# A change to a kernel

A Trainium2 kernel in raw Bass. Each change is traced through the code before it is run; then its result is given, and at the end why.

## The inputs

From the reference program:

~~~python
D_MODEL = 1024
BATCH = 1
SEQ = 128
DEPTH = 1
DEC_BATCH = 1
DEC_SEQ = 512
PAST_LEN = 128
GRID_W = 64
POS_BASE = 10000.0
N_DIR = 2
CONV_W = 4
LN_EPS = 1e-5
RMS_EPS = 1e-6
H_A = 4
DK_A = 128
DV_A = 128
QK_A = H_A * DK_A
W_A = H_A * DV_A
QKV_A = 2 * QK_A + W_A
CHUNK_A = 64
W_B = 512
NB_B = 4
BW_B = W_B // NB_B
LRU_C = 8.0
H_C = 4
DK_C = 128
DV_C = 128
QK_C = H_C * DK_C
W_C = H_C * DV_C
CHUNK_C = 64
N_GROUPS = 4
E_PER_GROUP = 8
N_EXPERTS = N_GROUPS * E_PER_GROUP
TOP_K = 2
D_EXPERT = 256
DN_ALPHA = (2 * DEPTH) ** 0.25
DN_BETA = (8 * DEPTH) ** -0.25
IN_SIZES = (QKV_A, W_B, W_A, N_DIR * H_A, N_DIR * H_A, W_B, QK_C, QK_C, W_C, W_C, N_DIR * H_C, N_DIR * H_C, 3 * D_MODEL)
N_IN = sum(IN_SIZES)
kernel_name = 'hybrid_bidir_deltanet_rglru_mlstm_hmoe_step'
~~~

The reference program's inputs, by name, type and shape:

~~~text
x_prompt: float32 [1, 128, 1024]
x_sample: float32 [1, 512, 1024]
state_delta: float32 [1, 1, 2, 4, 128, 128]
state_lru: float32 [1, 1, 2, 512]
state_mlstm_C: float32 [1, 1, 2, 4, 128, 128]
state_mlstm_n: float32 [1, 1, 2, 4, 128]
state_mlstm_m: float32 [1, 1, 2, 4]
c: float32 [1, 1024]
c_ctx: float32 [1024]
w_mod: float32 [1, 1024, 6144]
b_mod: float32 [1, 6144]
w_in: float32 [1, 1024, 8224]
conv_a: float32 [1, 4, 1536]
delta_a_log: float32 [1, 2, 4]
delta_dt_bias: float32 [1, 2, 4]
delta_norm: float32 [1, 128]
conv_b_w: float32 [1, 4, 512]
conv_b_b: float32 [1, 512]
lru_wa: float32 [1, 2, 4, 128, 128]
lru_ba: float32 [1, 2, 512]
lru_wx: float32 [1, 2, 4, 128, 128]
lru_bx: float32 [1, 2, 512]
lru_lambda: float32 [1, 2, 512]
mlstm_bi: float32 [1, 2, 4]
mlstm_bf: float32 [1, 2, 4]
mlstm_norm: float32 [1, 512]
w_pa: float32 [1, 512, 1024]
w_pb: float32 [1, 512, 1024]
w_pc: float32 [1, 512, 1024]
w_out: float32 [1, 1024, 1024]
ln1_g: float32 [1, 1024]
ln1_b: float32 [1, 1024]
ln2_g: float32 [1, 1024]
ln2_b: float32 [1, 1024]
w_rg: float32 [1, 1024, 4]
b_rg: float32 [1, 4]
w_re: float32 [1, 1024, 32]
b_re: float32 [1, 32]
w_e1: float32 [1, 32, 1024, 256]
w_e3: float32 [1, 32, 1024, 256]
w_e2: float32 [1, 32, 256, 1024]
~~~

## The kernel

This version passes the check below. Parts that the changes do not touch are left out, as marked.

~~~python
import math
import concourse.bass as bass
from concourse import mybir
F32 = mybir.dt.float32
I32 = mybir.dt.int32
ALU = mybir.AluOpType
ACT = mybir.ActivationFunctionType
AX = mybir.AxisListType.X
P = 128
D = 1024
KD = D // P
T_CTX, T_LAT = 128, 512
T = T_CTX + T_LAT
NT = T // P
H = 4
HD = 128
# ... lines 17 to 19 left out
NE = NG * EPG
DE = 256
# ... lines 22 to 25 left out
C_ID, C_TRI, C_ONE, C_NEG, C_SU, C_IOTA, C_COL = 0, 128, 384, 512, 768, 896, 1536
SPREAD = (lambda r: r, lambda r: r ^ 8, lambda r: 15 - r, lambda r: (7 - r) % 16)
ROW_AT = [16 * (p // 16) + SPREAD[p // 32](p % 16) for p in range(128)]
C_TOK1, C_TOKP = C_COL + 8, C_COL + 16
C_SEL = C_COL + 24
N_CONST = C_COL + 32
# ... lines 32 to 46 left out
class Steps:
    def __init__(self, nc, name, labels):
        self.sem = nc.alloc_semaphore(name)
        self.at = {x: n + 1 for n, x in enumerate(labels)}
        self.n, self.count = 0, len(labels)
        assert len(self.at) == len(labels), name
    def step(self, *label):
        self.n += 1
        assert self.at[label] == self.n, (label, self.at[label], self.n)
        return self.sem
    def after(self, *label):
        return self.at[label]
class LoopSteps(Steps):
    def credit(self, e):
        e.sem_inc(self.sem, self.count)
    def turn(self):
        self.n = 0
    def after(self, *label, turn):
        return (turn + 1) * self.count + self.at[label]
def program(nc, A, O, stop=99):
    cursor = [0]
    def sb(name, shape, dt=F32):
        n = 4
        for s in shape[1:]:
            n *= s
        off = cursor[0]
        cursor[0] = off + (n + 31) // 32 * 32
        assert cursor[0] <= 229344, (name, cursor[0])
        return nc.alloc_sbuf_tensor_at(name, list(shape), dt, offset=off)
    cursor[0] = (nc.sbuf_base + 63) // 64 * 64
    bank = [nc.alloc_psum_tensor(f"bank{i}", [P, 512], F32) for i in range(8)]
    def bc(ap, *shape):
        return ap.to_broadcast(list(shape))
    def heads(ap, n=HD):
        return ap.rearrange("p (h i) -> p h i", h=H)
    cst = sb("cst", [P, N_CONST])
# ... lines 83 to 97 left out
    ones = cst[:, C_ONE:C_ONE + P]
# ... lines 99 to 155 left out
    with nc.Block("ln1", no_gpsimd_drain=True) as block:
        @block.sync
        def _(sp):
            sp.dma_start(cond_in[:], A["cond"]).then_inc(got_cst, 16)
            sp.dma_start(vec[:], A["vecs"]).then_inc(got_cst, 16)
            sp.dma_start(cst[:, 0:P], A["consts"][:, 0:P]).then_inc(got_cst, 16)
            sp.dma_start(cst[:, C_COL:], A["consts"][:, C_COL:]).then_inc(got_cst, 16)
            for t in range(NT):
                sp.dma_start(x_sb[:, t, :], A["xs"][(t - 1) * P:t * P, :] if t else A["xp"]).then_inc(got_x[t], 16)
                if t == 0:
                    sp.dma_start(pos_c[:], A["pos"][0:P, D // 2:]).then_inc(got_pos, 16)
                    sp.dma_start(pos_r[:], A["pos"][:, 0:D // 2].rearrange("(t p) d -> p t d", p=P)).then_inc(got_pos, 16)
# ... lines 168 to 175 left out
            sp.dma_start(cst[:, P:C_COL], A["consts"][:, P:C_COL]).then_inc(got_lev, 16)
# ... lines 177 to 201 left out
        def _(dve):
# ... lines 203 to 207 left out
            for t in range(NT):
# ... lines 209 to 218 left out
                dve.wait_ge(vs.sem, vs.after("stat1", t))
# ... lines 220 to 366 left out
    with nc.Block("proj1", no_gpsimd_drain=True) as block:
# ... lines 368 to 542 left out
        def _(dve):
# ... lines 544 to 557 left out
            dve.tensor_tensor(spx[:, 0:40].rearrange("p (t s) -> p t s", s=8), smg[:, :, 8:16],
                              bc(row[:, R_DT:R_DT + 8].unsqueeze(1), P, NT, 8), ALU.add).then_inc(v1.step("sm", 1), 1)
            dve.tensor_tensor(spx[:, 40:80].rearrange("p (t s) -> p t s", s=8), smg[:, :, 24:32],
                              bc(row[:, R_BF:R_BF + 8].unsqueeze(1), P, NT, 8), ALU.add).then_inc(v1.step("sm", 2), 1)
            dve.tensor_tensor(smg[:, :, 16:24], smg[:, :, 16:24],
                              bc(row[:, R_BI:R_BI + 8].unsqueeze(1), P, NT, 8), ALU.add).then_inc(v1.step("sm", 3), 1)
# ... lines 564 to 570 left out
            dve.scalar_tensor_tensor(smg[:, :, 8:16], spx[:, 0:40].rearrange("p (t s) -> p t s", s=8), -1.0,
                                     bc(ea[:].unsqueeze(1), P, NT, 8), ALU.mult, ALU.mult).then_inc(v1.step("sm", 7), 1)
# ... lines 573 to 608 left out
            def unit(u):
# ... lines 610 to 677 left out
    def two(name, w=H * HD):
# ... lines 679 to 746 left out
    def both(*names):
# ... lines 748 to 775 left out
    for g in range(NT):
        more = g + 1 < NT
# ... lines 778 to 800 left out
    with nc.Block("delta", no_gpsimd_drain=True) as block:
# ... lines 802 to 874 left out
        def _(pe):
# ... lines 876 to 917 left out
            pe.matmul(bank[7][:, 120:160], ones, smg[:, :, 24:32], start=True, stop=True).then_inc(p3.step("gcs"), 1)
# ... lines 919 to 1034 left out
            for g in range(NT):
                more = g + 1 < NT
# ... lines 1037 to 1091 left out
            def square_sum(t):
# ... lines 1093 to 1098 left out
                pe.matmul(r_bank(n % 2)[:, :], ones, osq[:, t, :], start=True, stop=True).then_inc(p3.step("rms", t), 1)
# ... lines 1100 to 1115 left out
        def _(act):
# ... lines 1117 to 1213 left out
            for g in range(NT):
                more = g + 1 < NT
# ... lines 1216 to 1269 left out
        def _(dve):
# ... lines 1271 to 1276 left out
            for d in range(2):
                dve.tensor_tensor(aa[:, d, :, :], smg[:, :, 16 + 4 * d:20 + 4 * d], fc[:, 20 * d:20 * d + 20].rearrange("p (t h) -> p t h", h=H),
                                  ALU.subtract).then_inc(v3.step("a", d), 1)
            for d in range(2):
                dve.tensor_tensor(gx[:, 120 + 20 * d:140 + 20 * d].rearrange("p (t h) -> p t h", h=H),
                                  gx[:, 80:120].rearrange("p (t e) -> p t e", e=8)[:, :, 4 * d:4 * d + 4],
                                  gx[:, 40 + 20 * d:60 + 20 * d].rearrange("p (t h) -> p t h", h=H), ALU.subtract).then_inc(v3.step("diff", d), 1)
# ... lines 1284 to 1378 left out
            for g in range(NT):
                more = g + 1 < NT
# ... lines 1381 to 1522 left out
    def wide(d):
# ... lines 1524 to 1528 left out
    with nc.Block("mlstm", no_gpsimd_drain=True) as block:
# ... lines 1530 to 1635 left out
        def _(pe):
            def hd(t, h):
                return t[:, P * h:P * h + P]
            def gate(i):
# ... lines 1640 to 1647 left out
                mm.then_inc(p7.step("gate", i), 1)
# ... lines 1649 to 1714 left out
            def seven(x, p, banks, first_of, n):
                w, s_p = w_p[p % 2], w_s[p % 2]
                b = PAIRS[p][0]
                src, sums = (hT, hx) if x == "g" else (branch_y[b], yx[b - 1])
# ... lines 1719 to 1755 left out
            G_PAIR, Q_PAIR = ((bank[5], bank[4], bank[0]), 0, 4), ((bank[6], bank[7], bank[1]), 4, 2)
            ahead = None
            turns = [(1, "g", 3, 0), (1, "g", 4, 1), (1, "g", 6, 2), (1, "q", 6, 3), (2, "g", 1, 4)]
            for p in range(NPAIR):
                for x, (banks, first_of, n) in (("g", G_PAIR), ("q", Q_PAIR)):
# ... lines 1761 to 1766 left out
                    for i, _ in enumerate(products, 1 if x == "g" and p else 0):
                        if x == "q" and i == 4 and p + 1 < NPAIR:
                            ahead = seven("g", p + 1, *G_PAIR)
# ... lines 1770 to 1774 left out
        def _(act):
            def squash(i):
                act.wait_ge(p7.sem, p7.after("gate", i))
# ... lines 1778 to 1833 left out
        def _(dve):
# ... lines 1835 to 1854 left out
            def operand_sum(x, m):
# ... lines 1856 to 1858 left out
                if m == 1:
                    dve.wait_ge(p7.sem, p7.after("proj" if x else "gate", LOOP - 1))
# ... lines 1861 to 1879 left out
            for g in range(NT):
                for d in range(2):
                    dve.wait_ge(got_a[d], 16 * (g + 1))
                    dve.tensor_reduce(s4(d, X_AMAX), heads(am_[d][:]), AX, ALU.max).then_inc(v5.step("amax", g, d), 1)
# ... lines 1884 to 1887 left out
                for d in range(2):
                    dve.wait_ge(v5.sem, v5.after("am", g, d))
                    dve.tensor_reduce(s4(d, X_MLOC), heads(am_[d][:]), AX, ALU.max).then_inc(v5.step("mloc", g, d), 1)
# ... lines 1891 to 1895 left out
                for d in range(2):
                    dve.wait_ge(v5.sem, v5.after("Mend", g, d))
                    dve.tensor_tensor(s4(d, E_WINT), running(g, d), s4(d, X_M), ALU.subtract).then_inc(v5.step("e1", g, d), 1)
                for d in range(2):
                    dve.scalar_tensor_tensor(s4(d, E_EMT), fcol(g, d), -1.0, s4(d, X_M), ALU.mult,
                                             ALU.subtract).then_inc(v5.step("e2", g, d), 1)
                for d in range(2):
                    dve.tensor_tensor(s4(d, E_WTOK), aa[:, d, tile_of(g, d), :], s4(d, X_MEND), ALU.subtract).then_inc(v5.step("e3", g, d), 1)
                for d in range(2):
                    dve.tensor_tensor(s4(d, E_SINT), running(g, d), s4(d, X_MEND), ALU.subtract).then_inc(v5.step("e4", g, d), 1)
# ... lines 1906 to 1908 left out
                for d in range(2):
                    dve.tensor_tensor(heads(am_[d][:]), heads(am_[d][:]), bc(s4(d, X_M).unsqueeze(2), P, H, P),
                                      ALU.subtract).then_inc(v5.step("sub", g, d), 1)
# ... lines 1912 to 1915 left out
                for d in range(2):
                    dve.wait_ge(v5.sem, v5.after("pm", g, d))
                    dve.tensor_reduce(s4(d, X_DEN), heads(am_[d][:]), AX, ALU.add).then_inc(v5.step("dsum", g, d), 1)
# ... lines 1919 to 1931 left out
                for d in range(2):
                    dve.tensor_tensor(c_[d][:, :, 0:HD + 1], c_[d][:, :, 0:HD + 1], bc(s4(d, E_SINT).unsqueeze(2), P, H, HD + 1),
# ... lines 1934 to 1943 left out
                for d in range(2):
                    dve.wait_ge(p5.sem, p5.after("cu", g, d))
                    dve.wait_ge(v5.sem, v5.after("c0", g, d))
                    dve.tensor_tensor(c_[d][:, 0:3, 0:HD + 1], c_[d][:, 0:3, 0:HD + 1], wide(d)[:, :, 0:HD + 1], ALU.add)
# ... lines 1948 to 1967 left out
                for d in range(2):
# ... lines 1969 to 1972 left out
                    dve.tensor_tensor(value if again else heads(h_f[:, t, :]), value, bc(s4(d, X_DEN).unsqueeze(2), P, H, HD), ALU.mult).then_inc(v5.step("h", g, d), 1)
# ... lines 1974 to 1986 left out
            def norm(t):
# ... lines 1988 to 1991 left out
                for h in range(H):
                    x = h_f[:, t, P * h:P * h + P]
                    ins = dve.tensor_scalar(x, x, mv6[:, t, h, 0:1], rs6[:, t, h:h + 1], ALU.subtract, ALU.mult)
# ... lines 1995 to 2002 left out
            def four(x, p, banks, dst, between):
# ... lines 2004 to 2018 left out
                dve.tensor_tensor(q(1, 0), q(1, 0), o0, ALU.subtract).then_inc(v8c.step(x + "21", p), 1)
# ... lines 2020 to 2077 left out
            for p in range(NPAIR):
                four("g", p, (bank[5], bank[4], bank[0]), sg, gates_between(p))
                four("q", p, (bank[6], bank[7], bank[1]), pr, projections_between(p))
# ... lines 2081 to 2100 left out
    HS = 64
# ... lines 2102 to 2127 left out
    lv8 = turns8(NT, (0, ("g0", "res0", "s0", "g1", "res1", "s1", "mv", "rec", "gain", "x1", "t0", "t1", "mv2", "rec2",
                          "scale0", "scale1", "h20", "h21")))
    v8 = Steps(nc, "out_vector", lv8)
    a8 = Steps(nc, "out_scalar", turns8(NT + 2, (2, ("h0", "h1")), (0, ("sqrt", "sqrt2"))))
    g8 = Steps(nc, "out_gpsimd", [("pos", t) for t in range(1, NT)])
    p8 = Steps(nc, "out_tensor", turns8(NT + 3, (0, ("mix0", "mix1")), (3, ("lg",)), (2, ("tr0", "tr1"))))
    with nc.Block("out", no_gpsimd_drain=True) as block:
        @block.sync
        def _(sp):
            sp.dma_start(x1[:, 0, :], A["xp"]).then_inc(got_x2, 16)
            sp.dma_start(x1[:, 1:NT, :], A["xs"].rearrange("(t p) d -> p t d", p=P)).then_inc(got_x2, 16)
            sp.dma_start(pos2_c[:], A["pos"][0:P, D // 2:]).then_inc(got_x2, 16)
            sp.dma_start(pos2_r[:], A["pos"][:, 0:D // 2].rearrange("(t p) d -> p t d", p=P)).then_inc(got_x2, 16)
# ... lines 2141 to 2145 left out
            sp.wait_ge(g8.sem, g8.after("pos", NT - 1))
# ... lines 2147 to 2210 left out
        def _(pool):
            pool.wait_ge(got_x2, 64)
            for t in range(1, NT):
                lo, hi = x1[:, t, 0:D // 2], x1[:, t, D // 2:]
                pool.tensor_tensor(lo, lo, pos2_r[:, t - 1, :], ALU.add)
                pool.tensor_tensor(hi, hi, pos2_c[:], ALU.add).then_inc(g8.step("pos", t), 1)
        @block.vector
        def _(dve):
            half = lambda f: slice(512 * f, 512 * f + 512)
            def residual(t):
# ... lines 2221 to 2225 left out
                for f in range(2):
# ... lines 2227 to 2230 left out
                    if t:
                        dve.wait_ge(g8.sem, g8.after("pos", t))
# ... lines 2233 to 2236 left out
                dve.wait_ge(v8.sem, v8.after("s1", t))
                dve.bn_aggr(mv8[:, 0, t, :], st8[:, 0, :, :]).then_inc(v8.step("mv", t), 1)
            def norm(t):
                dve.wait_ge(a8.sem, a8.after("sqrt", t))
                dve.reciprocal(rs8[:, 0, t:t + 1], rs8[:, 0, t:t + 1]).then_inc(v8.step("rec", t), 1)
                dve.scalar_tensor_tensor(x1[:, t, :], x1[:, t, :], mv8[:, 0, t, 0:1], lnr[:, 0, :], ALU.subtract,
# ... lines 2243 to 2252 left out
            def norm2(t):
# ... lines 2254 to 2256 left out
                for f in range(2):
                    dve.scalar_tensor_tensor(m_[:, half(f)], x1[:, t, half(f)], mv8[:, 1, t, 0:1], rows[:, 3, c, half(f)], ALU.subtract,
# ... lines 2259 to 2272 left out
    NSTAT, NXH = 6, 2 * T // HS
    NSORT = NE - NSTAT
    QS = 32
    R_TOP, R_SOLO, R_PAIR = 2, 8, 14
    Q_STAT = 6 * R_TOP + 4 * (R_SOLO - R_TOP) + 2 * (R_PAIR - R_SOLO) + NSORT - R_PAIR
    Q_EXTRA = Q_STAT + 2 * NSTAT
    NP = QS * Q_EXTRA // P
    NX = NXH // 2
    NU = NP + NX
    NJ = T // HS
    U_SORT = NSTAT // 2
# ... lines 2284 to 2290 left out
    w1s = sb("w1s", [P, 13, NT])
    mk = sb("mk", [P, 2, NT, NE])
    mall = sb("mall", [P, NT, NE])
# ... lines 2294 to 2297 left out
    place = sb("place", [P, 2, NT])
    least = sb("least", [P, 2, NT, NU + 1])
    mku = sb("mku", [P, 2, NT, NU])
    rhs_off = cursor[0]
    rhs = sb("rhs", [P, 2, NT, 3, NU])
    ordm = nc.alloc_sbuf_tensor_at("ordm", [P, NSORT, NSORT], F32, offset=rhs_off)
    oneh = nc.alloc_sbuf_tensor_at("oneh", [P, 2 * NT, P], F32, offset=low_off)
    tmp_off = cursor[0]
    tmp = sb("tmp", [P, 2, NT, NE])
# ... lines 2307 to 2313 stand in the diff
    srt = nc.alloc_sbuf_tensor_at("srt", [P, 8, NSORT], F32, offset=lgt_off + 384)
    assert cursor[0] <= route_base + 15008
# ... lines 2316 to 2323 stand in the diff
    kind = sb("kind", [P, 2, NU])
    assert cursor[0] <= hT_off
    xg = [nc.alloc_sbuf_tensor_at(f"xg{i}", [P, D], F32, offset=o) for i, o in enumerate((hT_off + 8192, ring_off + 6144))]
    zeroed = nc.alloc_semaphore("gather_zeroed")
    gathered = [nc.alloc_semaphore(f"gathered{i}") for i in range(2)]
    last_row = []
    TOP = [(0, [0]), (1, [0, 1]), (2, [1])]
    SOLO = [(3 + i, [R_TOP + i]) for i in range(R_SOLO - R_TOP)]
    PAIR = [(9 + i, [R_SOLO + 2 * i + h for h in range(2)]) for i in range(3)]
# ... lines 2333 to 2341 left out
    def loads_of(n):
        if n < U_SORT:
            return [2 * n, 2 * n + 1]
        if n < NP:
            return [NSTAT + RANKS.index(r) for r in TURNS[n - U_SORT][1]]
        return [NE + 2 * (n - NP) + h for h in range(2)]
    def user_of(load):
        return [n for n in range(NU) if load in loads_of(n)][-1]
    def new_loads(n):
        return [x for x in loads_of(n) if x not in loads_of(n - 1)]
# ... lines 2352 to 2363 stand in the diff
            load_second(sp, A["experts"][3], 3)
            for h in range(2):
# ... lines 2366 to 2371 stand in the diff
            act.activation(w8[:, 0, :, 0:NG], w8[:, 0, :, 0:NG], ACT.Exp).then_inc(a9.step("gexp"), 1)
            act.wait_ge(v9.sem, v9.after("dm"))
            act.activation(w1s[:, T_E, :], w1s[:, T_E, :], ACT.Exp).then_inc(a9.step("dexp"), 1)
        @block.gpsimd
        def _(pool):
            last_row.extend([pool.to_reg(T - 1), pool.to_reg(2 * T - 1)])
            for x in range(2):
                pool.memset(xg[x][:], 0.0).then_inc(zeroed, 1)
# ... lines 2380 to 2385 stand in the diff
                                        bounds_check=last_row[0], oob_is_err=False).then_inc(gathered[x], 16)
        @block.tensor
# ... lines 2388 to 2401 stand in the diff
                               start=(n == 0), stop=(n == 2 * NT - 1))
            mm.then_inc(p9.step("tab"), 1)
            filler(pe, 24)
        @block.vector
        def _(dve):
            s1 = lambda x: w1s[:, x, :]
            b_ = lambda ap, n: bc(ap.unsqueeze(2), P, NT, n)
            iota = lambda n: bc(cst[:, C_IOTA:C_IOTA + n].unsqueeze(1), P, NT, n)
            flat = lambda ap: ap.rearrange("p k t -> p (k t)")
            def done(name):
                dve.wait_ge(v9.sem, v9.after(name))
            dve.tensor_tensor(lgt[:], bank[6][:, 0:64 * NT].rearrange("p (t x) -> p t x", x=64)[:, :, 0:NG + NE],
                                  bc(row[:, R_BRG:R_BRG + NG + NE].unsqueeze(1), P, NT, NG + NE), ALU.add).then_inc(v9.step("lgt"), 1)
            done("lgt")
            lg, le = lgt[:, :, 0:NG], lgt[:, :, NG:].rearrange("p t (g e) -> p t g e", g=NG)
            def first_max(x, n, best, low, work, out, names):
                dve.tensor_reduce(s1(best), x, AX, ALU.max).then_inc(v9.step(names[0]), 1)
                done(names[0])
                dve.tensor_tensor(work, x, b_(s1(best), n), ALU.is_equal).then_inc(v9.step(names[1]), 1)
# ... lines 2421 to 2423 left out
                dve.tensor_reduce(s1(low), work, AX, ALU.min).then_inc(v9.step(names[3]), 1)
                done(names[3])
                dve.tensor_tensor(out, work, b_(s1(low), n), ALU.is_equal).then_inc(v9.step(names[4]), 1)
                done(names[4])
            first_max(lg, NG, G_MAX, G_MIN, w8[:, 1, :, 0:NG], ohg[:], ("gmax", "geq", "gv", "gmin", "goh"))
            group = bc(ohg[:].unsqueeze(3), P, NT, NG, EPG)
            dve.tensor_tensor(lw[:], le, group, ALU.mult).then_inc(v9.step("lsel0"), 1)
            done("lsel0")
            dve.tensor_reduce(w8[:, 2, :, :], lw[:].rearrange("p t g e -> p t e g"), AX, ALU.add).then_inc(v9.step("lsel1"), 1)
# ... lines 2433 to 2440 left out
            dve.tensor_tensor(by_group(mall[:]), group, bc(ohs[:].unsqueeze(2), P, NT, NG, EPG), ALU.mult).then_inc(v9.step("mall"), 1)
            for k in range(2):
                dve.tensor_tensor(by_group(mk[:, k, :, :]), group, bc(ohk[:, k, :, :].unsqueeze(2), P, NT, NG, EPG),
                                  ALU.mult).then_inc(v9.step(f"mk{k + 1}"), 1)
            dve.tensor_tensor(w8[:, 0, :, 0:NG], lg, b_(s1(G_MAX), NG), ALU.subtract).then_inc(v9.step("gsub"), 1)
            dve.tensor_tensor(s1(T_E), s1(T_M2), s1(T_M1), ALU.subtract).then_inc(v9.step("dm"), 1)
            dve.wait_ge(a9.sem, a9.after("gexp"))
            dve.tensor_reduce(s1(G_SUM), w8[:, 0, :, 0:NG], AX, ALU.add).then_inc(v9.step("gsum"), 1)
            done("gsum")
            dve.reciprocal(s1(G_P), s1(G_SUM)).then_inc(v9.step("gp"), 1)
            dve.wait_ge(a9.sem, a9.after("dexp"))
            dve.tensor_scalar(s1(T_S), s1(T_E), 1.0, None, ALU.add).then_inc(v9.step("s"), 1)
# ... lines 2453 to 2480 stand in the diff
            dve.scalar_tensor_tensor(wide, pos, 2.0, few, ALU.mult, ALU.add).then_inc(v9.step("six"), 1)
            done("two")
            dve.scalar_tensor_tensor(room, pos, float(R_SOLO), twos, ALU.is_lt, ALU.add).then_inc(v9.step("room0"), 1)
            done("six")
            dve.scalar_tensor_tensor(both_, wide, 20.0, pos, ALU.min, ALU.add).then_inc(v9.step("four"), 1)
            dve.tensor_scalar(few, pos, float(R_PAIR), 1.0, ALU.is_lt, ALU.add).then_inc(v9.step("room1"), 1)
            done("four")
            dve.scalar_tensor_tensor(vals[:, 0, some], both_, 34.0, pos, ALU.min, ALU.add).then_inc(v9.step("base"), 1)
            done("room1")
            dve.scalar_tensor_tensor(vals[:, 2, some], room, 2.0, few, ALU.mult, ALU.add).then_inc(v9.step("room"), 1)
            done("room")
            dve.scalar_tensor_tensor(more[:, 2, :], vals[:, 2, :], -float(QS), count, ALU.mult, ALU.add).then_inc(v9.step("left"), 1)
            done("left")
            dve.scalar_tensor_tensor(tmp2[:], bc(cst[:, C_IOTA:C_IOTA + NJ].unsqueeze(1), P, NE, NJ), float(HS), bc(more[:, 2, :].unsqueeze(2), P, NE, NJ),
                                     ALU.mult, ALU.is_lt).then_inc(v9.step("more0"), 1)
            done("more0")
            dve.tensor_reduce(more[:, 0, :], tmp2[:], AX, ALU.add).then_inc(v9.step("more"), 1)
            done("more")
            dve.tensor_tensor_scan(more[:, 1, :], ones[:, 0:NE], more[:, 0, :], 0.0, ALU.mult, ALU.add).then_inc(v9.step("upto"), 1)
            done("upto")
            dve.tensor_tensor(more[:, 2, :], more[:, 1, :], more[:, 0, :], ALU.subtract).then_inc(v9.step("before"), 1)
            done("before")
            dve.scalar_tensor_tensor(more[:, 2, :], more[:, 2, :], float(HS // QS), vals[:, 2, :], ALU.mult, ALU.subtract).then_inc(v9.step("behind"), 1)
            done("behind")
            dve.scalar_tensor_tensor(vals[:, 1, :], more[:, 2, :], float(Q_EXTRA), vals[:, 0, :], ALU.add, ALU.subtract).then_inc(v9.step("jump"), 1)
            done("jump")
            dve.tensor_tensor(vtmp[:], bc(mk[:].rearrange("p k t e -> p (k t) e").unsqueeze(1), P, 3, 2 * NT, NE),
                              bc(vals[:].unsqueeze(2), P, 3, 2 * NT, NE), ALU.mult).then_inc(v9.step("off"), 1)
            done("off")
            dve.tensor_reduce(hj[:], vtmp[:], AX, ALU.add).then_inc(v9.step("off1"), 1)
            done("off1")
            dve.scalar_tensor_tensor(flat(beyond[:]), hj[:, 2, :], float(QS), flat(rk[:]), ALU.mult, ALU.is_le).then_inc(v9.step("q"), 1)
# ... lines 2513 to 2517 left out
            dve.scalar_tensor_tensor(slot[:], slot[:], float(QS), rk[:], ALU.mult, ALU.add).then_inc(v9.step("slot"), 1)
            done("slot")
            pairs = lambda ap: ap.rearrange("p k t e -> p (k t) e")
            dve.scalar_tensor_tensor(pairs(least[:]), bc(cst[:, C_IOTA:C_IOTA + NU + 1].unsqueeze(1), P, 2 * NT, NU + 1), float(P),
                                     bc(flat(slot[:]).unsqueeze(2), P, 2 * NT, NU + 1), ALU.mult, ALU.is_le).then_inc(v9.step("least"), 1)
            done("least")
            dve.tensor_reduce(flat(place[:]), pairs(least[:])[:, :, 1:NU + 1], AX, ALU.add).then_inc(v9.step("unit"), 1)
            done("unit")
# ... lines 2526 to 2537 stand in the diff
            dve.wait_ge(p9.sem, p9.after("tab"))
            slots = bank[1][:, 0:2 * NU].rearrange("p (a e) -> p a e", a=2)
            dve.tensor_scalar(tab[:], slots, 1.0, 65536.0, ALU.is_lt, ALU.mult).then_inc(v9.step("tab"), 1)
            done("tab")
            dve.scalar_tensor_tensor(idx[:], slots, -1.0, tab[:], ALU.add, ALU.add).then_inc(v9.step("idx"), 1)
# ... lines 2543 to 2564 stand in the diff
    yo = [nc.alloc_sbuf_tensor_at(f"yo{i}", [P, D], F32, offset=o) for i, o in enumerate((route_base + 8192, rows_off + 40960))]
    uh = nc.alloc_sbuf_tensor_at("uh", [P, 2, DE], F32, offset=ring_off + 18432)
    hidT = nc.alloc_sbuf_tensor_at("hidT", [P, 2, 2 * P], F32, offset=route_base + 12288)
    scattered = [nc.alloc_semaphore(f"scattered{i}") for i in range(2)]
    EXPERT = lambda n: A["experts"][bass.ds(n, 1)].rearrange("a p n -> (a p) n")
    class Marks:
        def __init__(self, name, labels):
            self.sem = {x: nc.alloc_semaphore(f"{name}_{x}") for x in labels}
    pt_m = Marks("te", ("xT", "hT", "f1a", "f1", "f2"))
# ... lines 2574 to 2584 left out
    def sync_units(sp):
        def first_half(expert, x, i):
            if x == 6:
                sp.wait_ge(x1_sent, 16 * NT)
            else:
                sp.wait_ge(pt_m.sem[("f1a", "f1")[i]], user_of(in_slot(x)[-2]) + 1)
            load_half(sp, EXPERT(expert), x, i)
        def first_halves(expert, x):
            for i in range(2):
# ... lines 2594 to 2600 stand in the diff
            load_second(sp, EXPERT(expert), x % 7)
        def sorted_loads(load, n):
            for x in new_loads(n):
                if x > NSTAT + 1 or (load is second and x > NSTAT):
                    load(expert_of(x), x)
        def extra_loads(load, n):
# ... lines 2607 to 2613 stand in the diff
            if x == NSTAT:
                second(expert_of(x), x)
        for n in range(U_SORT, NP):
            sorted_loads(first_halves, n)
            if n > U_SORT:
                sorted_loads(second, n - 1)
        units = sp.value_load(extra[0:1, 0:1], min_val=0, max_val=NXH)
        extra_loads(first_halves, NP)
        sorted_loads(second, NP - 1)
        def rest(n):
            with sp.If(on(units, n)):
                if n + 1 < NU:
                    extra_loads(first_halves, n + 1)
                extra_loads(second, n)
                if n + 1 < NU:
# ... lines 2629 to 2636 left out
        def all_scattered(n):
            with sp.If(on(units, n)):
                sp.wait_ge(scattered[n % 2], in2(n))
                if n + 1 < NU:
# ... lines 2641 to 2643 left out
        for t in range(NT):
            for cs, got in [(slice(0, 512), got_y0), (slice(512, D), got_y[0])] if t == 0 else [(slice(0, D), got_y[t])]:
# ... lines 2646 to 2648 left out
    def pool_units(pool):
        def prepare(n):
# ... lines 2651 to 2654 left out
            if n >= 2:
                pool.tensor_copy(ig[:, n % 6, :], idx[:, 0, unit_at(n):unit_at(n) + 1])
            pool.tensor_copy(gsc[:, n % 6, :], gate[:, unit_at(n):unit_at(n) + 1]).then_inc(po_m.sem["small"], 1)
            if n >= 2:
                pool.wait_ge(po_m.sem["small"], n + 1)
                pool.indirect_dma_start(xg[n % 2][:], None, h2d, bass.IndirectOffsetOnAxis(ig[:, n % 6, :], 0),
                                        bounds_check=last_row[0], oob_is_err=False).then_inc(gathered[n % 2], 16)
        def scatter(n):
            if n >= 2:
                pool.wait_ge(scattered[n % 2], in2(n - 2))
            pool.tensor_copy(isc[:, n % 6, :], idx[:, 1, unit_at(n):unit_at(n) + 1]).then_inc(po_m.sem["rows"], 1)
# ... lines 2666 to 2674 left out
        units = pool.value_load(extra[0:1, 0:1], min_val=0, max_val=NXH)
# ... lines 2676 to 2682 left out
        def rest(n):
            with pool.If(on(units, n)):
                if n + 4 < NU:
# ... lines 2686 to 2690 left out
                if n + 1 < NU:
# ... lines 2692 to 2694 left out
    def pe_units(pe):
        def xT(n):
            pe.wait_ge(gathered[n % 2], in2(n))
# ... lines 2698 to 2719 left out
        def parts(n):
            w = P // len(loads_of(n))
            return [(slice(w * h, w * h + w), x) for h, x in enumerate(loads_of(n))]
# ... lines 2723 to 2758 left out
        units = pe.value_load(extra[0:1, 0:1], min_val=0, max_val=NXH)
        def xT_if(n):
            if n < NU:
# ... lines 2762 to 2764 left out
        def ffn1_if(n):
            if n < NU:
# ... lines 2767 to 2780 left out
        def rest(n):
            with pe.If(on(units, n)):
# ... lines 2783 to 2789 left out
                if n + 1 < NU:
# ... lines 2791 to 2794 left out
    def act_units(act):
# ... lines 2796 to 2817 left out
        units = act.value_load(extra[0:1, 0:1], min_val=0, max_val=NXH)
        def x_if(n):
            if n < NU:
# ... lines 2821 to 2823 left out
        def tanh_if(n):
            if n < NU:
# ... lines 2826 to 2834 left out
        def rest(n):
            with act.If(on(units, n)):
# ... lines 2837 to 2839 left out
                if n + 1 < NU:
# ... lines 2841 to 2843 left out
    def dve_units(dve):
# ... lines 2845 to 2877 left out
        units = dve.value_load(extra[0:1, 0:1], min_val=0, max_val=NXH)
        def x_if(n):
            if n < NU:
# ... lines 2881 to 2883 left out
        def hid_if(n):
            if n < NU:
# ... lines 2886 to 2888 left out
        def row_if(n):
            if n < NU:
# ... lines 2891 to 2901 left out
        def rest(n):
            with dve.If(on(units, n)):
# ... lines 2904 to 2907 left out
                if n + 1 < NU:
# ... lines 2909 to 2934 left out
    v11 = Steps(nc, "final_vector", turns8(NT + 1, (0, ("res0", "res1", "sum", "mv")), (1, ("rec", "gain", "out"))))
    a11 = Steps(nc, "final_scalar", [(x, t) for t in range(NT) for x in ("square", "sqrt")])
    p11 = Steps(nc, "final_tensor", [("sum", t) for t in range(NT)])
    with nc.Block("final", no_gpsimd_drain=True) as block:
# ... lines 2939 to 2955 left out
        def _(act):
            for t in range(NT):
                act.wait_ge(v11.sem, v11.after("mv", t))
                act.activation(yt[:, t, 1, :], x1[:, t, :], ACT.Square, bias=mv11[:, t, 0:1], accum_out=mv11[:, t, 1:2]).then_inc(
# ... lines 2960 to 2963 left out
        def _(dve):
            def residual(t):
                dve.wait_ge(got_x1[t], 16)
                dve.wait_ge(p11.sem, p11.after("sum", t))
                for f in range(2):
                    fs = slice(512 * f, 512 * f + 512)
                    dve.scalar_tensor_tensor(x1[:, t, fs], x1[:, t, fs], ALPHA, bank[2 * (t % 4) + f][:, :], ALU.mult, ALU.add,
                                             accum_out=st11[:, f, t:t + 1]).then_inc(v11.step(f"res{f}", t), 1)
# ... lines 2972 to 2991 left out
def host_layout(i):
# ... lines 2993 to 3019 left out
    for b, name in enumerate(("w_pa", "w_pb", "w_pc")):
        gate = w_in[:, 5152 + D * b:5152 + D * (b + 1)].reshape(KD, P, KD, P)
        gate, proj = gate.transpose(2, 1, 0, 3), f[name][0].reshape(4, P, KD, P).transpose(2, 1, 0, 3)
# ... lines 3023 to 3029 left out
    first = experts[:, :, :KD * 2 * DE].reshape(NE, P, KD, 2, DE)
# ... lines 3031 to 3036 left out
def shape_constants():
# ... lines 3038 to 3057 left out
    pos = np.concatenate([np.sin(ar), np.cos(ar), np.sin(ac), np.cos(ac)], axis=-1).astype(np.float32)
# ... lines 3059 to 3078 left out
~~~

## The check

Each version is built for the chip and then run in the instruction-level simulator with its race detector on. The run must end, and the outputs must be finite and agree with the reference within bounds. A version can fail by a data race, a semaphore race, a deadlock, NaN or inf, wrong values, a read of memory that it has not written, or a refusal by the build. The simulator fills memory that was never written with NaN and refuses most reads of bytes that still belong to an earlier tile.

## Change 1, to the kernel above

~~~diff
--- before.py
+++ after.py
@@ -2307,7 +2307,9 @@
     tmp2 = nc.alloc_sbuf_tensor_at("tmp2", [P, NE, NJ], F32, offset=low_off + 5120)
     more = nc.alloc_sbuf_tensor_at("more", [P, 3, NE], F32, offset=low_off + 7456 + 8 * NU)
     vtmp = nc.alloc_sbuf_tensor_at("vtmp", [P, 3, 2 * NT, NE], F32, offset=tmp_off)
-    whose = sb("whose", [P, NXH, NE])
+    whose = sb("whose", [P, NE])
+    larger = sb("larger", [P, NSORT])
+    picked = sb("picked", [P, 5])
     tab = nc.alloc_sbuf_tensor_at("tab", [P, 2, NU], F32, offset=low_off + 7456)
     lgt_off = route_base
     vals = nc.alloc_sbuf_tensor_at("vals", [P, 3, NE], F32, offset=lgt_off)
@@ -2316,8 +2318,8 @@
     cursor[0] = low_off + 8192
     idx = sb("idx", [P, 2, NU], I32)
     gate = sb("gate", [P, NU])
-    extra = sb("extra", [P, 1 + NXH], I32)
-    order = sb("order", [P, NSORT], I32)
+    extra = sb("extra", [P, 2], I32)
+    order = sb("order", [P, 1], I32)
     ig = sb("ig", [P, 6, 1], I32)
     isc = sb("isc", [P, 6, 1], I32)
     gsc = sb("gsc", [P, 6, 1])
@@ -2352,12 +2354,13 @@
     G_MAX, G_MIN, G_SUM, G_P, T_M1, T_M2, T_N1, T_N2, T_E, T_S, W_1, W_2, _ = range(13)
     lv9 = ["lgt", "gmax", "geq", "gv", "gmin", "goh", "lsel0", "lsel1", "m1", "eq1", "v1", "mn1", "oh1", "le2",
            "m2", "eq2", "v2", "mn2", "oh2", "ohs", "mall", "mk1", "mk2", "gsub", "dm", "gsum", "gp", "s", "r", "w1", "w2"]
-    lv9 += ["stat0", "stat1", "rank", "rank1", "key", "ahead", "pos", "top", "two", "six", "room0", "four", "room1", "base", "room", "left",
+    lv9 += ["stat0", "stat1", "row_no", "row_at", "key_at", "key", "ahead", "rank", "rank1", "top", "two", "six", "room0", "four", "room1", "base", "room", "left",
             "more0", "more", "upto", "before", "behind", "jump", "off", "off1", "q", "w", "u", "slot"]
-    lv9 += ["least", "unit", "place", "mku", "rhs0", "rhs1", "rhs2"] + [("oneh", n) for n in range(2 * NT)]
-    lv9 += ["tab", "idx", "gate", "kind0", "kind1", "whose", "whose1", "extra", "n_extra", "ord0", "ord1", "ord2", "order"]
+    lv9 += ["least", "unit", "place", "mku", "rhs2"] + [("oneh", n) for n in range(2 * NT)]
+    lv9 += ["tab", "idx", "gate", "kind0", "kind1", "ord", "order", "whose", "extra", "n_extra"]
     v9 = Steps(nc, "route_vector", [x if isinstance(x, tuple) else (x,) for x in lv9])
-    a9, p9 = Steps(nc, "route_scalar", [("gexp",), ("dexp",)]), Steps(nc, "route_tensor", [("rank",), ("tab",)])
+    a9, p9 = Steps(nc, "route_scalar", [("gexp",), ("dexp",)]), Steps(nc, "route_tensor", [("count",), ("rank",), ("pos",), ("tab",)])
+    g9 = Steps(nc, "route_gpsimd", [("rhs0",), ("rhs1",)])
     with nc.Block("route", no_gpsimd_drain=True) as block:
         @block.sync
         def _(sp):
@@ -2366,6 +2369,7 @@
                 load_first(sp, A["experts"][4 + h], 4 + h)
             load_second(sp, A["experts"][4], 4)
             sp.wait_ge(v9.sem, v9.after("order"))
+            sp.wait_ge(gathered[0], 16)
         @block.scalar
         def _(act):
             act.wait_ge(v9.sem, v9.after("gsub"))
@@ -2380,6 +2384,11 @@
             pool.wait_ge(zeroed, 2)
             for x in range(3):
                 pool.wait_ge(sent8[x], 16 * len(range(x, NT, 3)))
+            first = cst[:, C_TOK1:C_TOK1 + NT].unsqueeze(1)
+            both = cst[:, C_TOK1:C_TOK1 + 16].rearrange("p (k t) -> p k t", k=2)[:, :, 0:NT]
+            pool.wait_ge(v9.sem, v9.after("mku"))
+            pool.tensor_tensor(rhs[:, :, :, 0, :], mku[:], bc(first.unsqueeze(3), P, 2, NT, NU), ALU.mult).then_inc(g9.step("rhs0"), 1)
+            pool.tensor_tensor(rhs[:, :, :, 1, :], mku[:], bc(both.unsqueeze(3), P, 2, NT, NU), ALU.mult).then_inc(g9.step("rhs1"), 1)
             pool.wait_ge(v9.sem, v9.after("idx"))
             for x in range(2):
                 pool.indirect_dma_start(xg[x][:], None, h2d, bass.IndirectOffsetOnAxis(idx[:, 0, unit_at(x):unit_at(x) + 1], 0),
@@ -2388,14 +2397,20 @@
         def _(pe):
             filler(pe, 14)
             pe.wait_ge(v9.sem, v9.after("mall"))
+            for t in range(NT):
+                mm = pe.matmul(bank[2][0:NSORT, 0:2], mall[:, t, NSTAT:NE], ones[:, 0:2], start=(t == 0), stop=(t == NT - 1))
+            mm.then_inc(p9.step("count"), 1)
             pe.matmul(bank[0][:, 0:NE * NT], cst[:, C_SU:C_SU + P], mall[:].rearrange("p t e -> p (t e)"),
                       start=True, stop=False, skip_group_check=True)
             for j in range(1, NT + 1):
                 mm = pe.matmul(bank[0][:, NE * j:NE * NT + NE], ones, mall[:, 0:NT + 1 - j, :].rearrange("p t e -> p (t e)"),
                                start=False, stop=(j == NT), skip_group_check=True)
             mm.then_inc(p9.step("rank"), 1)
+            pe.wait_ge(v9.sem, v9.after("ahead"))
+            pe.matmul(bank[3][:, 0:NSORT], ones[0:NSORT, 0:P], larger[0:NSORT, :], start=True, stop=True).then_inc(p9.step("pos"), 1)
             filler(pe, 48)
             pe.wait_ge(v9.sem, v9.after("rhs2"))
+            pe.wait_ge(g9.sem, g9.after("rhs1"))
             for n in range(2 * NT):
                 pe.wait_ge(v9.sem, v9.after("oneh", n))
                 mm = pe.matmul(bank[1][:, 0:3 * NU], oneh[:, n, :], rhs[:, n % 2, n // 2, :, :].rearrange("p a e -> p (a e)"),
@@ -2453,28 +2468,34 @@
             done("s")
             dve.reciprocal(s1(T_S), s1(T_S)).then_inc(v9.step("r"), 1)
             done("r")
-            dve.tensor_tensor(s1(W_1), s1(T_S), s1(G_P), ALU.mult).then_inc(v9.step("w1"), 1)
+            dve.scalar_tensor_tensor(s1(W_1), s1(T_S), 0.5, s1(G_P), ALU.mult, ALU.mult).then_inc(v9.step("w1"), 1)
             done("w1")
             dve.tensor_tensor(s1(W_2), s1(W_1), s1(T_E), ALU.mult).then_inc(v9.step("w2"), 1)
             dve.tensor_scalar(vals[:, 0, 0:NSTAT], cst[:, C_IOTA:C_IOTA + NSTAT], 2.0, float(Q_STAT), ALU.mult, ALU.add).then_inc(v9.step("stat0"), 1)
             dve.memset(vals[:, 2, 0:NSTAT], float(HS // QS)).then_inc(v9.step("stat1"), 1)
+            row_no, row_at, key_at, ordered, over = (picked[:, x:x + 1] for x in range(5))
+            dve.tensor_scalar(row_no, cst[:, C_TOK1:C_TOK1 + 1], -1.0, None, ALU.add).then_inc(v9.step("row_no"), 1)
+            dve.tensor_scalar(row_at, cst[:, C_TOK1:C_TOK1 + 1], float(NSTAT - 1), None, ALU.add).then_inc(v9.step("row_at"), 1)
+            done("row_at")
+            dve.wait_ge(p9.sem, p9.after("count"))
+            dve.scalar_tensor_tensor(key_at[0:NSORT, :], bank[2][0:NSORT, 0:1], float(NE), row_at[0:NSORT, :], ALU.mult,
+                                     ALU.subtract).then_inc(v9.step("key_at"), 1)
             dve.wait_ge(p9.sem, p9.after("rank"))
             rank = bank[0][:, 0:NE * NT].rearrange("p (t e) -> p t e", e=NE)
             count = bank[0][:, NE * NT:NE * NT + NE]
+            key, few, wide, both_, room, twos = (srt[:, x, :] for x in range(6))
+            pos = bank[3][:, 0:NSORT]
+            some = slice(NSTAT, NE)
+            dve.scalar_tensor_tensor(key, bank[0][:, NE * NT + NSTAT:NE * NT + NE], float(NE), cst[:, C_IOTA + NSTAT:C_IOTA + NE],
+                                     ALU.mult, ALU.subtract).then_inc(v9.step("key"), 1)
+            done("key")
+            dve.scalar_tensor_tensor(larger[0:NSORT, :], key[0:NSORT, :], key_at[0:NSORT, :], ones[0:NSORT, 0:NSORT], ALU.is_lt,
+                                     ALU.mult).then_inc(v9.step("ahead"), 1)
             dve.tensor_tensor(tmp[:], mk[:], bc(rank.unsqueeze(1), P, 2, NT, NE), ALU.mult).then_inc(v9.step("rank"), 1)
             done("rank")
             dve.tensor_reduce(rk[:], tmp[:], AX, ALU.add).then_inc(v9.step("rank1"), 1)
             done("rank1")
-            key, pos, few, wide, both_, room, twos = (srt[:, x, :] for x in range(7))
-            some = slice(NSTAT, NE)
-            dve.scalar_tensor_tensor(key, bank[0][:, NE * NT + NSTAT:NE * NT + NE], float(NE), cst[:, C_IOTA + NSTAT:C_IOTA + NE],
-                                     ALU.mult, ALU.subtract).then_inc(v9.step("key"), 1)
-            done("key")
-            dve.tensor_tensor(ordm[:], bc(key.unsqueeze(1), P, NSORT, NSORT), bc(key.unsqueeze(2), P, NSORT, NSORT),
-                              ALU.is_gt).then_inc(v9.step("ahead"), 1)
-            done("ahead")
-            dve.tensor_reduce(pos, ordm[:], AX, ALU.add).then_inc(v9.step("pos"), 1)
-            done("pos")
+            dve.wait_ge(p9.sem, p9.after("pos"))
             dve.tensor_scalar(few, pos, 2.0, 4.0, ALU.mult, ALU.min).then_inc(v9.step("top"), 1)
             dve.tensor_scalar(twos, pos, float(R_TOP), None, ALU.is_lt).then_inc(v9.step("two"), 1)
             done("top")
@@ -2526,12 +2547,8 @@
             dve.scalar_tensor_tensor(place[:], place[:], -float(P), slot[:], ALU.mult, ALU.add).then_inc(v9.step("place"), 1)
             dve.tensor_tensor(mku[:], least[:, :, :, 0:NU], least[:, :, :, 1:NU + 1], ALU.subtract).then_inc(v9.step("mku"), 1)
             done("mku")
-            first = cst[:, C_TOK1:C_TOK1 + NT].unsqueeze(1)
-            both = cst[:, C_TOK1:C_TOK1 + 16].rearrange("p (k t) -> p k t", k=2)[:, :, 0:NT]
-            dve.tensor_tensor(rhs[:, :, :, 0, :], mku[:], bc(first.unsqueeze(3), P, 2, NT, NU), ALU.mult).then_inc(v9.step("rhs0"), 1)
-            dve.tensor_tensor(rhs[:, :, :, 1, :], mku[:], bc(both.unsqueeze(3), P, 2, NT, NU), ALU.mult).then_inc(v9.step("rhs1"), 1)
-            dve.scalar_tensor_tensor(rhs[:, :, :, 2, :], mku[:], 0.5, bc(w1s[:, W_1:W_1 + 2, :].unsqueeze(3), P, 2, NT, NU), ALU.mult,
-                                     ALU.mult).then_inc(v9.step("rhs2"), 1)
+            dve.tensor_tensor(rhs[:, :, :, 2, :], mku[:], bc(w1s[:, W_1:W_1 + 2, :].unsqueeze(3), P, 2, NT, NU),
+                              ALU.mult).then_inc(v9.step("rhs2"), 1)
             for n in range(2 * NT):
                 dve.tensor_scalar(oneh[:, n, :], cst[:, C_IOTA:C_IOTA + P], place[:, n % 2, n // 2:n // 2 + 1], None,
                                   ALU.is_equal).then_inc(v9.step("oneh", n), 1)
@@ -2543,22 +2560,15 @@
             dve.tensor_scalar(gate[:], bank[1][:, 2 * NU:3 * NU], 1.0, None, ALU.mult).then_inc(v9.step("gate"), 1)
             dve.tensor_scalar(kind[:, 0, :], bank[1][:, 0:NU], float(P), None, ALU.is_le).then_inc(v9.step("kind0"), 1)
             dve.tensor_scalar(kind[:, 1, :], bank[1][:, 0:NU], float(P), None, ALU.is_gt).then_inc(v9.step("kind1"), 1)
-            sums = bc(more[:, 1, :].unsqueeze(1), P, NXH, NE)
-            dve.tensor_tensor(whose[:], sums, bc(cst[:, C_IOTA:C_IOTA + NXH].unsqueeze(2), P, NXH, NE), ALU.is_le).then_inc(v9.step("whose"), 1)
+            dve.scalar_tensor_tensor(ordm[:, 0, :], pos, row_no, cst[:, C_IOTA + NSTAT:C_IOTA + NE], ALU.is_equal, ALU.mult,
+                                     accum_out=ordered).then_inc(v9.step("ord"), 1)
+            done("ord")
+            dve.tensor_scalar(order[:], ordered, 1.0, None, ALU.mult).then_inc(v9.step("order"), 1)
+            dve.scalar_tensor_tensor(whose[:], more[:, 1, :], row_no, ones[:, 0:NE], ALU.is_le, ALU.mult,
+                                     accum_out=over).then_inc(v9.step("whose"), 1)
             done("whose")
-            dve.tensor_reduce(tmp2[:, 0:NXH, 0], whose[:], AX, ALU.add).then_inc(v9.step("whose1"), 1)
-            done("whose1")
-            dve.tensor_scalar(extra[:, 1:1 + NXH], tmp2[:, 0:NXH, 0], float(NE - 1), None, ALU.min).then_inc(v9.step("extra"), 1)
+            dve.tensor_scalar(extra[:, 1:2], over, float(NE - 1), None, ALU.min).then_inc(v9.step("extra"), 1)
             dve.tensor_scalar(extra[:, 0:1], more[:, 1, NE - 1:NE], 1.0, None, ALU.mult).then_inc(v9.step("n_extra"), 1)
-            dve.tensor_tensor(ordm[:], bc(pos.unsqueeze(1), P, NSORT, NSORT), bc(cst[:, C_IOTA:C_IOTA + NSORT].unsqueeze(2), P, NSORT, NSORT),
-                              ALU.is_equal).then_inc(v9.step("ord0"), 1)
-            done("ord0")
-            dve.tensor_tensor(ordm[:], ordm[:], bc(cst[:, C_IOTA + NSTAT:C_IOTA + NE].unsqueeze(1), P, NSORT, NSORT),
-                              ALU.mult).then_inc(v9.step("ord1"), 1)
-            done("ord1")
-            dve.tensor_reduce(key, ordm[:], AX, ALU.add).then_inc(v9.step("ord2"), 1)
-            done("ord2")
-            dve.tensor_scalar(order[:], key, 1.0, None, ALU.mult).then_inc(v9.step("order"), 1)
     if stop <= 9:
         return dict(locals())
     xgT = nc.alloc_sbuf_tensor_at("xgT", [P, 2, KD, P], F32, offset=route_base)
@@ -2594,7 +2604,7 @@
                 first_half(expert, x, i)
         def expert_of(x):
             r = RANKS[x - NSTAT]
-            return sp.value_load(order[0:1, r:r + 1], min_val=0, max_val=NE - 1)
+            return sp.value_load(order[r:r + 1, 0:1], min_val=0, max_val=NE - 1)
         def second(expert, x):
             if x >= 7:
                 sp.wait_ge(pt_m.sem["f2"], user_of(x - 7) + 1)
@@ -2607,7 +2617,7 @@
             u = 2 * (n - NP)
             for h, x in enumerate(loads_of(n)):
                 with sp.If(units > u + h):
-                    load(sp.value_load(extra[0:1, 1 + u + h:2 + u + h], min_val=0, max_val=NE - 1), x)
+                    load(sp.value_load(extra[u + h:u + h + 1, 1:2], min_val=0, max_val=NE - 1), x)
         assert NSTAT == 6
         for x in (NSTAT, NSTAT + 1):
             first_halves(expert_of(x), x)
~~~

### Trace

1. The hunks in order.
   - Allocations: `whose` shrinks to [P, NE]; `larger` [P, NSORT] and `picked` [P, 5] are new; `extra` becomes [P, 2] and `order` [P, 1].
   - Labels: `lv9` is reordered, `p9` gains "count" and "pos", and `g9` is new.
   - Sync: adds `sp.wait_ge(gathered[0], 16)`.
   - Pool: takes over "rhs0" and "rhs1".
   - Tensor: adds a count matmul into bank 2, a pos matmul into bank 3 and a wait on g9.
   - Vector: W_1 is halved, the sort is rewritten, and `pos` now lives in PSUM bank 3.
   - Tail: `order` and `whose` are computed per partition with `accum_out`.
   - Loads: `order[r:r + 1, 0:1]` and `extra[u + h:u + h + 1, 1:2]`.

2. Sizes. NE = 32, NSTAT = 6, NSORT = 26, T = 640, HS = 64, so NXH = 20 and NX = 10. Q_STAT = 12 + 24 + 12 + 12 = 60, Q_EXTRA = 72, NP = 32·72/128 = 18, NU = 28. `whose` falls from 2560 to 128 bytes, while `larger` adds 128 and `picked` 32. The region shrinks, so `assert cursor[0] <= route_base + 15008` is easier. `vtmp` at `tmp_off` needs 3·10·32·4 = 3840 bytes. `tmp` is 2·5·32·4 = 1280 bytes, so `vtmp` runs 2560 bytes past it. Formerly those 2560 bytes were exactly `whose`. They now cover `whose` (128), `larger` (128), `picked` (32) and 2272 bytes beyond.

3. Does the overlap of `vtmp` destroy live data? `vtmp` is written at "off". `larger` is written at "ahead" and read by the PE pos matmul, which ends before the "pos" wait, so it is dead by then. `whose` is written after. `picked` is the suspect: it starts at tmp_off + 1280 + 128 + 128 = +1536 and ends at +1568, wholly inside the 3840 bytes.
   - Its column 0 is `row_no`, written at "row_no", before "off". After "off" it is read again by `dve.scalar_tensor_tensor(ordm[:, 0, :], pos, row_no, ...)` and by `whose[:], more[:, 1, :], row_no`.
   - Between them `dve.tensor_tensor(vtmp[:], ...)` writes all 3840 bytes.
   
   This holds if `whose`, `larger` and `picked` follow `tmp` directly. The printed lines run `tmp = sb(...)`, three `alloc_sbuf_tensor_at` calls that leave the cursor alone, then `whose`, `larger`, `picked`. Sizes round to 32 bytes. So the offsets are certain.

4. What value does `row_no` have afterwards? Byte +1536 is float 384 of `vtmp`'s 960. The layout is [3, 10, 32], so float 384 is plane 1 (floats 320 to 639), index 64, which is k·t = 2, e = 0. Its value is `mk[p, 0, t=2, e=0] * vals[:, 1, 0]`: zero unless token 256 + p's first choice is expert 0, else the jump of expert 0. Hence `row_no` becomes 0 on almost every partition. Is it rewritten later? The diff writes it only at `dve.tensor_scalar(row_no, cst[:, C_TOK1...], -1.0, ...)`. The left-out lines 2513 to 2517 lie between "q" and "slot", and their labels "w" and "u" are existing ones; `lv9` holds one "row_no" only and `step` asserts each label's order, so no second labelled write exists.

5. Consequence for `order`. `ord` computes (pos == row_no) · (expert id), summed. With `row_no` 0 on partition r, the sum is the expert at position 0, for nearly every r. `value_load(order[r:r + 1, 0:1])` then gives the top expert for every rank, so the sorted units load the wrong weights. Tokens sit in slots by `pos`, not `order`, so ranks 1 to 25 use rank 0's experts. That is finite but wrong. The value stays in 0..31 because it is a sum of one id or zero, so `min_val`/`max_val` hold; a partition holding a jump equal to no position gives 0, also in range.

6. Does a race arise first? `vtmp` and the reads of `row_no` are both on Vector, ordered through `done("off")` and later waits. The PE reads `larger` before `p9` "pos", which Vector awaits before "off". `row_at` is consumed at "key_at" and `key_at` at "ahead"; their reader is Vector too, and "off" comes after many `done` waits including "top", whose counter covers "ahead". No race from the overlap.

7. Same-engine hazards. The "ahead" instruction reads `key_at` after only `done("key")`; "key" is numbered after "key_at" on the one counter, so the wait covers it. "key_at" reads `row_at` after `done("row_at")`. At the tail, `row_no`'s write precedes many waits.

8. Label order: "row_no", "row_at", "key_at", "key", "ahead", "rank", "rank1", "top" matches the code; the tail "ord", "order", "whose", "extra", "n_extra" matches. `p9` order is count, rank, pos, tab, matching the PE.

9. PSUM. "ord" has one PSUM tensor, `pos`, and the rest in SBUF. "base" also has one, and "key_at" one. The Trainium skill allows one PSUM tensor input for a VectorE instruction. Bank 3 is written only by the pos matmul among printed lines; bank 2's count uses 26 partitions. Whether `filler` touches these banks is left out.

10. Pool's rhs. `rhs` shares `rhs_off` with `ordm`; `ordm[:, 0, :]` is written at "ord", after `p9` "tab", so the PE reads are done. Pool waits on "mku", and `w`-planes 0 and 1 are apart from plane 2. PE waits for both. `both`, `first` are SBUF constants, loaded in ln1. As to memory, these operands are all in SBUF, as GpSimd needs.

11. The sums. Key is count·32 − id; `larger[q, e]` is 1 where key[e] < key_at[q], and summing over q yields the number ahead of e. key_at is count·32 − (C_TOK1 + 5); with C_TOK1 = p + 1 (as `row_no` implies), that is id = p + 6, matching. `key[0:NSORT, :]` reads its own partition's broadcast row. Halving moved into W_1 and carries to W_2, so gates agree.

12. `sp.wait_ge(gathered[0], 16)` is met by Pool's first gather, which waits on "idx"; nothing there depends on what SP issues after this wait, so no deadlock. Later waits on `gathered` use PE's count, which is left out but unaltered.

13. Weighing: steps 3 to 5 give a fault certain on every schedule. `whose[:]` equally uses a clobbered `row_no`, which makes every extra load the first one. No uninitialised read arises, since the bytes are written, and raw offset aliases inside `alloc_sbuf_tensor_at` are this kernel's own practice, with the aliasing accesses ordered. Forecast: the run ends, finite, with wrong expert weights for most sorted ranks.

Verdict before the run: it gives wrong values (chance of passing: 6 in 100).

### Result

The version read memory that it had not written, or went out of bounds.

~~~text
RuntimeError: Attempt to read data for sbuf tensor picked_6934 (id: 203) accessed memory that's potentially conflicting with
  - vtmp_6931 (line 2309, 
~~~

## Trying a fix

Step 3 found this fault: `picked_6934` is the `picked` whose `row_no` column is read after `vtmp_6931`, placed on line 2309, has written over it. The message is cut after "(line 2309,". The five columns need bytes outside `vtmp`; the unnamed thirteenth row of `w1s` has exactly five.

~~~diff
--- before.py
+++ after.py
@@ -2310,5 +2310,4 @@
     whose = sb("whose", [P, NE])
     larger = sb("larger", [P, NSORT])
-    picked = sb("picked", [P, 5])
     tab = nc.alloc_sbuf_tensor_at("tab", [P, 2, NU], F32, offset=low_off + 7456)
     lgt_off = route_base
@@ -2474,5 +2473,5 @@
             dve.tensor_scalar(vals[:, 0, 0:NSTAT], cst[:, C_IOTA:C_IOTA + NSTAT], 2.0, float(Q_STAT), ALU.mult, ALU.add).then_inc(v9.step("stat0"), 1)
             dve.memset(vals[:, 2, 0:NSTAT], float(HS // QS)).then_inc(v9.step("stat1"), 1)
-            row_no, row_at, key_at, ordered, over = (picked[:, x:x + 1] for x in range(5))
+            row_no, row_at, key_at, ordered, over = (w1s[:, 12, x:x + 1] for x in range(5))
             dve.tensor_scalar(row_no, cst[:, C_TOK1:C_TOK1 + 1], -1.0, None, ALU.add).then_inc(v9.step("row_no"), 1)
             dve.tensor_scalar(row_at, cst[:, C_TOK1:C_TOK1 + 1], float(NSTAT - 1), None, ALU.add).then_inc(v9.step("row_at"), 1)
~~~

`w1s` must already survive "off", because `rhs2` reads its weights afterwards, so `row_no` survives too. Row 12 is the `_` of `range(13)` and `NT` is 5, so all columns fit and no space is added. `larger` is dead before `vtmp` and `whose` is written after it. The remaining risks are a left-out use of row 12 and a second fault that the early stop hid, such as in the later per-partition loads. A pass is likely. Chance of passing: 87 in 100.

The patched version passed the check.

The run confirms that moving the five columns out of `vtmp`'s range removes the refusal, and that no second fault follows it in the simulator; the patched version was not run on a chip. The patch cures the fault, adds no wait and gives up only the separate `picked` tensor. The forecast's argument from `rhs2` reaches only that read: `row_no` is read later, at "ord" and "whose", and the passing run bears that out. No other printed place needs mending.

## Why change 1 failed

The deciding rule comes from the stated check: the simulator refuses most reads through one tensor of bytes that another has taken over, even when both accesses are on one engine and in order.

Before the change, the bytes past `tmp` belonged to `whose`, which was written only after `vtmp`'s last read, so no value had to live across "off".

By the code's arithmetic a chip would be harmed too: `row_no` would hold products from `vtmp`, so the expert order would be wrong (not run).

The trace in hindsight. Steps 3 to 5 reached the real overwrite, and their offsets recount correctly. Step 13 went wrong: "No uninitialised read arises, since the bytes are written, and raw offset aliases inside `alloc_sbuf_tensor_at` are this kernel's own practice". It took written and ordered bytes to be enough for the checker and so chose wrong values. The refusal stops the run before any output is compared.

The kernel's own aliases differ in what they carry across the overwrite: `whose` was written after `vtmp`'s last read and then read under its own name, while `row_no` was written before `vtmp` and read after it.

The second effect named in step 13, the `whose` sum using the same `row_no`, has the same cause. The patched version does not have it, since `row_no` there lies in `w1s`.

To carry over. When a buffer that padded out a raw-offset alias is shrunk, recompute which new tensors fall under the alias and whether any is written before the alias's write and read after it with no new write of its own between. Under this checker most such reads are refused as another tensor's bytes before wrong values can be compared.
